# Two transformer layers mixing attention, retention and state-space heads, then feed-forward

A Trainium2 kernel in Tile, and a series of changes to it. Each change is traced through the code, then its result is given.

For each of two layers, `mixers` runs a state-space (SSD) loop over six heads, an attention loop over six heads and a retention loop over four heads, with `NQ` of 6 token tiles in layer 0 and 4 in layer 1. Projections of the input are written as generators by `tm_group`. Each step multiplies one token tile on the tensor engine into a PSUM tile, lets a `c_...` function evacuate it, usually into a DRAM tile such as `szd` or `qrd`, and yields. `run(fill, n)` advances a chain of these generators between the steps of the head loops, so the point at which a DRAM tile is written depends on how many steps have been run. Tags with a fixed number of slots (`wh`, `wl`, `pb`, `pc`, `n9` and others) hold the weights and intermediates, and the dependencies tracked on every tile, DRAM tiles included, order reads and writes as the code lists them.

## The inputs

The reference program's inputs, by name, type and shape:

~~~text
x: float32 [1, 512, 1024]
c: float32 [1, 1024]
ctx: float32 [1, 256, 1024]
c_ctx: float32 [1024]
w_mod: float32 [2, 1024, 6144]
b_mod: float32 [2, 6144]
norm_g: float32 [2, 4, 1024]
w_in: float32 [2, 1024, 2956]
w_out: float32 [2, 1024, 1024]
q_norm_g: float32 [2, 64]
k_norm_g: float32 [2, 64]
ret_decay_logit: float32 [2, 2, 4]
ret_gn_g: float32 [2, 256]
ret_gn_b: float32 [2, 256]
ssd_conv_w: float32 [2, 5, 896]
ssd_conv_b: float32 [2, 896]
ssd_dt_bias: float32 [2, 2, 6]
ssd_a_log: float32 [2, 2, 6]
ssd_d: float32 [2, 6]
ssd_norm_g: float32 [2, 384]
w_ff1: float32 [2, 1024, 4096]
w_ff2: float32 [2, 4096, 1024]
~~~

## The kernel

This version passes the check below. Parts that the changes do not touch are left out, as marked.

~~~python
from contextlib import ExitStack
import numpy as np
import concourse.bass as bass
import concourse.tile as tile
from concourse import mybir
from concourse._compat import with_exitstack
F32 = mybir.dt.float32
F32R = mybir.dt.float32r
F16 = mybir.dt.float16
I32 = mybir.dt.int32
BF16 = mybir.dt.bfloat16
AF = mybir.ActivationFunctionType
ALU = mybir.AluOpType
AX = mybir.AxisListType
PSUM = bass.MemoryType.PSUM
DRAM = bass.MemoryType.DRAM
D = 1024
SEQ = 512
CTX = 256
TOK = SEQ + CTX
DEPTH = 2
KC = D // 128
FF = 4 * D
GRID_W = 64
THETA = 10000.0
EPS = 1e-6
C_ID, C_TU, C_TL, C_COS, C_SIN, C_END = 0, 128, 256, 384, 640, 896
REL = 256
QA, KA, VA, QR, KR, VR, GR, Z0, XBC, DT0 = 0, 384, 512, 640, 896, 1152, 1408, 1664, 2048, 2944
R_B, R_G, R_CW, R_CB, R_SG, R_END = 0, 48, 80, 115, 122, 125
P_QG, P_KG, P_DTB, P_AL, P_RD, P_SD, P_END = 0, 64, 128, 140, 152, 160, 166
# ... lines 32 to 52 left out
def bc(ap, axis, n):
    a = ap.unsqueeze(axis)
    shape = list(a.shape)
    shape[axis] = n
    return a.broadcast_to(shape)
def run(gen, n=99):
    for _ in range(n):
        if next(gen, 0) == 0:
            break
# ... lines 62 to 91 left out
):
    nc = tc.nc
    V, S, G, T = nc.vector, nc.scalar, nc.gpsimd, nc.tensor
    def dump(name, ap):
        if dbg is not None and name in dbg:
            nc.sync.dma_start(dbg[name], ap)
    cp = ctx.enter_context(tc.tile_pool(name="cp", bufs=1))
    sm = ctx.enter_context(tc.tile_pool(name="sm", bufs=2))
    wp = ctx.enter_context(tc.tile_pool(name="wp", bufs=1))
    pp = ctx.enter_context(tc.tile_pool(name="pp", bufs=2, space=PSUM))
    dp = ctx.enter_context(tc.tile_pool(name="dp", bufs=1, space=DRAM))
    def pA(shape, name):
        return pp.tile(shape, F32, tag="pa", name=name)
    def pB(shape, name):
        return pp.tile(shape, F32, tag="pb", name=name)
    def pC(shape, name):
        return pp.tile(shape, F32, tag="pc", name=name)
    ident = cp.tile([128, 128], F32, name="ident")
    nc.sync.dma_start(ident, cst_d[:, C_ID : C_ID + 128])
    sel = cp.tile([128, 4], F32, name="sel")
# ... lines 112 to 115 left out
    for n in (2, 4):
        grp[n] = cp.tile([128, n], F32, name=f"grp{n}")
# ... lines 118 to 120 left out
    epsc = cp.tile([128, 1], F32, name="epsc")
    G.memset(epsc, EPS)
    onehot = cp.tile([128, 12], F32R, name="onehot")
    V.tensor_tensor(onehot, ident[:, 0:12], ident[:, 32:44], ALU.add)
    def transpose(o, i):
        T.transpose(o, i, ident[: i.shape[0], : i.shape[0]])
    def rsqrt(y, xin, n, use):
        h = sm.tile([128, n], F32, tag=f"rh_{use}", name="rq_h", bufs=2 if use in ("x", "qk") else 1)
        t = sm.tile([128, n], F32, tag=f"rt_{use}", name="rq_t", bufs=2 if use in ("x", "qk") else 1)
        i = t.bitcast(I32)
        V.tensor_single_scalar(i, xin.bitcast(I32), 1, ALU.arith_shift_right)
        V.tensor_scalar(y.bitcast(I32), i, -1.0, float(0x5F3759DF), ALU.mult, ALU.add)
        V.tensor_scalar(h, xin, -0.5, None, ALU.mult)
        for _ in range(3):
            if n == 1:
                V.scalar_tensor_tensor(t, y, h, y, ALU.mult, ALU.mult)
            else:
                V.tensor_tensor(t, y, y, ALU.mult)
                V.tensor_tensor(t, t, h, ALU.mult)
            V.scalar_tensor_tensor(y, t, 1.5, y, ALU.add, ALU.mult)
    def rsqrt_mean(y, ssum, use, D=D, n=1):
        h = sm.tile([128, n], F32, tag=f"mh_{use}", name="rm_h", bufs=3 if n == 1 else 1)
        t = sm.tile([128, n], F32, tag=f"mt_{use}", name="rm_t", bufs=3 if n == 1 else 1)
# ... lines 144 to 152 left out
    def softplus(y, xin, n):
        e = sm.tile([128, n], F32, tag="sp_e", name="sp_e", bufs=1)
        s = sm.tile([128, n], F32, tag="sp_s", name="sp_s", bufs=1)
        q = sm.tile([128, n], F32, tag="sp_q", name="sp_q", bufs=1)
# ... lines 157 to 168 left out
    def wraw(src, shape, name):
        r = wp.tile([128, 1024], F32, tag="wr", name=f"wr_{name}", bufs=3)
        v = r[:, : shape[1] * shape[2]].rearrange("p (a b) -> p a b", a=shape[1])
        for s_ap, c0, n0 in src:
            nc.sync.dma_start(v[:, :, c0 : c0 + n0], s_ap)
        return v
    def wunit(src, shape, name, lo_eng=None, pool=None):
        h = (pool or wp).tile([128, 2144 if pool is None else 2048], F32R, tag="wh", name=f"wh_{name}", bufs=2 if name[:2] == "o1" and pool else 1 if pool else 3)
        l = (pool or wp).tile([128, 2144 if pool is None else 2048], F32R, tag="wl", name=f"wl_{name}", bufs=2 if name[:2] == "o1" and pool else 1 if pool else 3)
# ... lines 178 to 187 left out
    def wcols(w, k0, cols):
        return lambda a0, an: [(krows(w, k0 + a0, an, c, n), o, n) for c, o, n in cols]
    def krows(w, k0, kn, c0, cn):
        return w[k0 * 128 : (k0 + kn) * 128, c0 : c0 + cn].rearrange("(k p) n -> p k n", p=128)
    crow = sm.tile([R_END, 128], F32, tag="prow", name="crow", bufs=1)[0:16]
# ... lines 193 to 196 left out
    craw = sm.tile([128, 16], F32, tag="craw", name="craw")
    cth = sm.tile([128, 16], F32, tag="cth", name="cth")
    S.activation(craw, cps, AF.Copy, scale=0.5)
    S.activation(cth, craw, AF.Tanh)
    csil = cp.tile([128, KC, 2], F32, name="csil")
    V.scalar_tensor_tensor(csil.rearrange("p k v -> p v k"), cth.rearrange("p (v k) -> p v k", v=2), 1.0,
                           craw.rearrange("p (v k) -> p v k", v=2), ALU.add, ALU.mult)
    chl = cp.tile([128, KC, 4], F32R, name="chl")
    V.tensor_copy(chl[:, :, 0:4:2], csil)
    V.tensor_tensor(chl[:, :, 1:4:2], csil, chl[:, :, 0:4:2].bitcast(F32), ALU.subtract)
    grow = [dp.tile([2, 2, D], F32, name=f"grow{l}") for l in range(DEPTH)]
    pcol = [cp.tile([128, R_END], F32, name=f"pcol{l}") for l in range(DEPTH)]
    abc = [cp.tile([128, 4, KC, 2], F32, name=f"abc{l}") for l in range(DEPTH)]
    def load_pcol(l):
        r = sm.tile([R_END, 128], F32, tag="prow", name=f"prow{l}", bufs=1)
# ... lines 212 to 224 left out
    def mod_cols(l, sec, q, nrow):
# ... lines 226 to 233 left out
        t = sm.tile([128, 2, 4], F32, tag="mc_t", name=f"mc{l}_{sec}")
# ... lines 235 to 239 left out
        else:
            u = sm.tile([128, 4, 4], F32, tag="mc_u", name=f"mu{l}_{sec}")
# ... lines 242 to 251 left out
        else:
# ... lines 253 to 255 left out
            r = sm.tile([R_END, 128], F32, tag="prow", name=f"grow{l}_{sec}", bufs=1)[:8]
# ... lines 257 to 318 left out
    def cond_cols(n):
        m = 128 // n
        K = D // m
        r = sm.tile([R_END, 128], F32, tag="prow", name="crow_g", bufs=1)
# ... lines 323 to 327 left out
        a = sm.tile([128, 2 * K], F32, tag=f"cg_a{n}", name="cg_a", bufs=1)
        t = sm.tile([128, 2 * K], F32, tag="cg_t", name="cg_t", bufs=1)
# ... lines 330 to 333 left out
    def mod_groups(secs, acc, cs):
        n = len(secs)
        m = 128 // n
        for k in range(D // m):
            if k % 2 == 0:
                r2 = wp.tile([128, 1024], F32, tag="wr", name=f"wr_mg{secs[0][0]}_{secs[0][1]}_{k}", bufs=3).rearrange(
# ... lines 340 to 355 left out
        r = sm.tile([128, 2, 4, n], F32, tag="mg_r", name=f"mg{secs[0][0]}_{secs[0][1]}", bufs=1)
# ... lines 357 to 360 left out
    def gate_row(pool, l, which, stream):
        g = pool.tile([128, D], F32, tag="gate", name=f"gr{l}{which}{stream}")
        nc.sync.dma_start(g, grow[l][which, stream].partition_broadcast(128))
        return g
    def norm_stat(src, junk, root=True):
        ss = sm.tile([128, 1], F32, tag="nss", name="nss", bufs=3)
        rs = sm.tile([128, 1], F32, tag="nrs", name="nrs", bufs=3)
# ... lines 368 to 374 left out
    def modulate(q, xv, tt, l, which, hT, lo_eng=None, ks=(0, KC), cut=KC // 2):
        st = 0 if tt < 4 else 1
        for k in range(*ks):
            A = abc[l][:, 2 * which, k, st : st + 1]
            B = abc[l][:, 2 * which + 1, k, st : st + 1]
# ... lines 380 to 399 left out
    def mm3(o, a, b, first, last):
        T.matmul(o, a[0], b[0], start=first, stop=False)
        T.matmul(o, a[0], b[1], start=False, stop=False)
        T.matmul(o, a[1], b[0], start=False, stop=last)
    xmid = [dp.tile([TOK, D], F32, name=f"xmid{l}") for l in range(DEPTH)]
    xend = dp.tile([TOK, D], F32, name="xend")
    def rows(ap, tt):
        return ap[tt * 128 : (tt + 1) * 128, :]
    def x_in(l, tt):
        if l == 0:
            return rows(x[0], tt) if tt < 4 else rows(xctx[0], tt - 4)
        return rows(xend, tt)
    def tiles(pool, name, n=6):
        return (pool.tile([128, n, KC, 128], F32R, tag="bigh", name=f"{name}_h"),
                pool.tile([128, n, KC, 128], F32R, tag="bigl", name=f"{name}_l"))
    def big(pool, name, ntok=TOK):
        return (pool.tile([128, KC, ntok], F32R, tag="bigh", name=f"{name}_h"),
                pool.tile([128, KC, ntok], F32R, tag="bigl", name=f"{name}_l"))
    def kv_unit(l):
        return wunit(wcols(w_in[l], 0, [(KA, 0, 256), (DT0, 256, 12)]), (128, 8, 268), f"kv{l}")
    def xbc_unit(l, js, eng=None):
        n = 128 * len(js)
        return wunit(wcols(w_in[l], 0, [(XBC + js[0] * 128, 0, n)]), (128, 8, n), f"xbc{l}{js[0]}", eng)
    def mixers(l, mp, hT, alloc_mix, kvw=None):
        wc = l < DEPTH - 1
        NQ = 6 if wc else 4
        NT = NQ * 128
        t3 = lambda shape, name, dt=F32: mp.tile(shape, dt, tag="t3", name=f"{name}{l}", bufs=4)
        u3 = lambda shape, name, dt=F32: mp.tile(shape, dt, tag="u3", name=f"{name}{l}", bufs=6)
        n9 = lambda shape, name, dt=F32: mp.tile(shape, dt, tag="n9", name=f"{name}{l}", bufs=2)
        m6 = lambda shape, name, dt=F32: mp.tile(shape, dt, tag="m6", name=f"{name}{l}", bufs=3)
        s1 = lambda shape, name, dt=F32: mp.tile(shape, dt, tag="s1", name=f"{name}{l}", bufs=3)
        par = pars[l]
        cst = mp.tile([128, C_END - C_TU], F32, tag="cst", name=f"cst{l}")
# ... lines 434 to 438 left out
        rel = mp.tile([128, REL], F32, tag="rel", name=f"rel{l}")
        nc.sync.dma_start(rel, rel_d)
        qad = dp.tile([TOK, 384], F32, name=f"qad{l}")
        kad = dp.tile([TOK, 128], F32, name=f"kad{l}")
        vad = dp.tile([TOK, 128], F32, name=f"vad{l}")
        qrd = dp.tile([TOK, 256], F32, name=f"qrd{l}")
        krd = dp.tile([TOK, 256], F32, name=f"krd{l}")
        vrd = dp.tile([TOK, 256], F32, name=f"vrd{l}")
        sgd = dp.tile([TOK, 256], F32, name=f"sgd{l}")
        szd = dp.tile([TOK, 384], F32, name=f"szd{l}")
        ssdd = dp.tile([TOK, 384], F32, name=f"ssdd{l}")
        attd = dp.tile([384, TOK], F32, name=f"attd{l}")
# ... lines 451 to 453 left out
        hh, hl = hT
        def tm_group(name, n, cols, nt, consume, banks=(pB,), us=None):
            us = us or [wunit(wcols(w_in[l], 4 * u, cols), (128, 4, n), f"{name}{l}{u}", G if name == "qa" else None) for u in range(2)]
            for tt in range(nt):
                q = banks[tt % len(banks)]([128, 512], f"{name}p{l}{tt}")
                for k in range(KC):
                    u, i = divmod(k, KC // len(us))
                    mm3(q[:, :n], (hh[:, tt, k, :], hl[:, tt, k, :]), (us[u][0][:, i, :], us[u][1][:, i, :]), k == 0, k == KC - 1)
                consume(tt, q)
                yield
        def stage(n, name):
            return mp.tile([128, 512], F32, tag="st", name=f"st_{name}{l}", bufs=3)[:, :n]
        def rope(st, t, nh):
            t2 = s1([128, 384], "rp")[:, : nh * 64]
            sv = sinv[:, t].rearrange("p (x d) -> p x d", x=2)
            G.tensor_tensor(v4(t2)[:, :, :, 0:16], v4(st)[:, :, :, 16:32], bc(sv[:, :, 0:16], 1, nh), ALU.mult)
            G.tensor_tensor(v4(t2)[:, :, :, 16:32], v4(st)[:, :, :, 0:16], bc(sv[:, :, 16:32], 1, nh), ALU.mult)
            G.tensor_tensor(v3(st), v3(st), bc(cosv[:, t], 1, nh), ALU.mult)
            G.tensor_tensor(st, st, t2, ALU.add)
        def qk_norm(q, st, t, nh, goff, ms=None):
            n = nh * 64
            late = ms is not None
            if not late:
                ms = sm.tile([128, 8], F32, tag="qk_m", name="qk_m")[:, :nh]
                rs = sm.tile([128, 8], F32, tag="qk_r", name="qk_r")[:, :nh]
# ... lines 479 to 489 left out
        dtr = cp.tile([128, 6, 12], F32, tag="dtr", name=f"dtr{l}")
        kvr = {}
        kvt = m6([128, 6, 256], "kvt")
        def c_kv(t, q):
            if t % 3 == 0 and l == 0:
                kvr[t // 3] = kvt[:, t : t + 3, :]
            elif t % 3 == 0:
                kvr[t // 3] = wp.tile([128, D], F32, tag="wr", name=f"kvr{l}{t}", bufs=3)[:, 0:768].rearrange(
                    "p (t c) -> p t c", t=3)
            S.activation(kvr[t // 3][:, t % 3, :], q[:, 0:256], AF.Copy)
            V.tensor_tensor(dtr[:, t, :], q[:, 256:268], par[:, P_DTB : P_DTB + 12], ALU.add)
# ... lines 501 to 505 left out
        def kv_post():
            for i in range(2):
# ... lines 508 to 511 left out
                ms = sm.tile([128, 3, 2], F32, tag="km", name=f"km{l}{i}")
                rs = sm.tile([128, 3, 2], F32, tag="kr", name=f"kr{l}{i}")
# ... lines 514 to 524 left out
        def mod_secs(*secs):
            if l == 0:
                for s in secs:
                    yield from (mod_whole if s in (6,7,8,9,) else mod_split)(0, s, lambda shape, name: mp.tile([128, 512], F32, tag="fcol", name=name)[: shape[0]])
        def chain(*gens):
            for g in gens:
                yield from g
        mods_gen = mod_secs(*range(4, 10))
        dtv = mp.tile([128, 6, 12], F32, tag="dtv", name=f"dtv{l}")
        la = mp.tile([128, 6, 12], F32, tag="la", name=f"la{l}")
        fcol = mp.tile([128, 512], F32, tag="fcol", name=f"fcol{l}")[:, :384].rearrange("p (t c) -> p t c", t=6)
        wst = mp.tile([128, 6, 12], F32, tag="wst", name=f"wst{l}")
        dec = mp.tile([128, 6, 12], F32, tag="dec", name=f"dec{l}")
        expf = mp.tile([128, 6, 12], F32, tag="expf", name=f"expf{l}")
        ncol = mp.tile([128, 6, 12], F32, tag="ncol", name=f"ncol{l}")
        frow = u3([128, TOK], "frow", F32R)
        def decays():
            softplus(dtv.rearrange("p a b -> p (a b)"), dtr.rearrange("p a b -> p (a b)"), 72)
            ea = sm.tile([128, 12], F32, tag="ea", name=f"ea{l}")
# ... lines 544 to 567 left out
        BT, CT = {}, {}
# ... lines 569 to 608 left out
        for js in ((3, 4), (5, 6), (0, 1), (2,)):
            h, lo = kvw[1] if js[0] == 3 and len(kvw) > 1 else xbc_unit(l, js)
            for i, j in enumerate(js):
                cwu[j] = (h[:, :, i * 128 : (i + 1) * 128], lo[:, :, i * 128 : (i + 1) * 128])
                conv_chunk(j)
                if j == 4:
                    kv_post()
                if j == 5:
                    decays()
        y_tok = n9([128, 6, 384], "y_tok")
        gfb = {}
        def ssd_mask(g):
            q = pA([128, 6, 128], f"G{l}{g}")
            for t in range(NQ):
                T.matmul(q[:, t, :], BT[g][:, tcol(t) : tcol(t) + 128], CT[g][:, tcol(t) : tcol(t) + 128], start=True, stop=True)
            gfb[g] = m6([128, 2, 6, 128], f"gfb{g}")
            V.tensor_tensor(gfb[g][:, 0, :NQ], q[:, :NQ], bc(triu, 1, NQ), ALU.mult)
            V.tensor_tensor(gfb[g][:, 1, :NQ], q[:, :NQ], gfb[g][:, 0, :NQ], ALU.subtract)
        mats = {}
        def ssd_head_a(h):
            g = h // 3
            gf = gfb[g]
            a = t3([128, 6, 128], f"a{h}")
            for d in range(2):
                r = 6 * d + h
                qf = pA([128, 6, 128], f"F{l}{h}{d}")
                qv = qf.rearrange("p a b -> p (a b)")
                oh = onehot[:, r : r + 1].broadcast_to([128, 128])
                T.matmul(qv[:, 0:512], oh, frow[:, 0:512], start=True, stop=True)
                if wc:
                    T.matmul(qv[:, 512:768], oh, frow[:, 512:768], start=True, stop=True)
                for t in range(NQ):
                    if d == 0:
                        S.activation(a[:, t, :], qf[:, t, :], AF.Identity, bias=ncol[:, t, r : r + 1])
                    else:
                        V.scalar_tensor_tensor(a[:, t, :], qf[:, t, :], ncol[:, t, r : r + 1], a[:, t, :], ALU.add, ALU.min)
            S.activation(a[:, :NQ], a[:, :NQ], AF.Exp)
            tb = t3([128, 6, 128], f"tb{h}")
            G.tensor_tensor(tb[:, :NQ], gf[:, 1, :NQ], bc(dtv[:, :NQ, 6 + h], 2, 128), ALU.mult)
            for t in range(NQ):
                V.scalar_tensor_tensor(tb[:, t, :], gf[:, 0, t, :], dtv[:, t, h : h + 1], tb[:, t, :], ALU.mult, ALU.add)
            G.tensor_tensor(tb[:, :NQ], tb[:, :NQ], a[:, :NQ], ALU.mult)
            mats[h] = tb
        def ssd_head_b(h):
            o = 64 * (h % 2)
            xc = slice((h // 2) * 128, (h // 2 + 1) * 128)
            for t0, t1 in ((0, 4), (4, 6))[: 2 if wc else 1]:
                q = pC([128, t1 - t0, 128], f"yi{l}{h}{t0}")
                for t in range(t0, t1):
                    T.matmul(q[:, t - t0, :], mats[h][:, t, :], xs_tok[:, t, xc], start=True, stop=True)
                yv = y_tok[:, t0:t1, h * 64 : (h + 1) * 64]
                V.tensor_tensor(yv, yv, q[:, :, o : o + 64], ALU.add)
        sst = [mp.tile([128, 6, 64], F32, tag=f"S{d}", name=f"S{l}{d}") for d in range(2)]
        orders = ([4, 5, 0, 1, 2, 3], [5, 4, 3, 2, 1, 0])
        def ssd_state(i):
            for d in range(2):
# ... lines 665 to 668 left out
                if i < 5:
                    vw = s1([128, 6, 64], "vw")
                    V.tensor_tensor(vw, v3(xs_tok[:, t]), bc(wst[:, t, hs], 2, 64), ALU.mult)
                if i > 0 and (wc or t < 4):
                    q = pC([128, 6, 64], f"in{l}{d}{i}")
                    for g in range(2):
                        T.matmul(f2(q[:, 3 * g : 3 * g + 3, :]), CT[g][:, tcol(t) : tcol(t) + 128],
                                 f2(st[:, 3 * g : 3 * g + 3, :]), start=True, stop=True)
                    yv = v3(y_tok[:, t])
                    for h in range(6):
                        V.scalar_tensor_tensor(yv[:, h, :], q[:, h, :], expf[:, t, 6 * d + h : 6 * d + h + 1], yv[:, h, :],
                                               ALU.mult, ALU.add)
                if i < 5:
                    q = pC([128, 6, 64], f"ds{l}{d}{i}")
                    for g in range(2):
                        T.matmul(f2(q[:, 3 * g : 3 * g + 3, :]), b_tok[:, t, g * 128 : (g + 1) * 128],
# ... lines 685 to 691 left out
        qss = mp.tile([128, 6, 6], F32, tag="qss", name=f"qss{l}")
        qrs = mp.tile([128, 6, 6], F32, tag="qrs", name=f"qrs{l}")
        G.memset(qss, 1.0)
        def c_qa(t, q):
            st = stage(384, f"qa{t}")
            qk_norm(q[:, 0:384], st, t, 6, P_QG, qss[:, t, :])
            nc.sync.dma_start(tv(qad)[:, t, :], st)
        def c_krv(t, q):
            st = stage(512, f"krv{t}")
            S.activation(st, q, AF.Copy)
            if t < 4:
                rope(st[:, 0:256], t, 4)
            nc.sync.dma_start(tv(krd)[:, t, :], st[:, 0:256])
            nc.sync.dma_start(tv(vrd)[:, t, :], st[:, 256:512])
        def c_qg(t, q):
            st = stage(512, f"qg{t}")
            th = s1([128, 384], f"th{t}")[:, 0:256]
            S.activation(st[:, 0:256], q[:, 0:256], AF.Copy)
            S.activation(th, q[:, 256:512], AF.Tanh, scale=0.5)
            S.activation(st[:, 256:512], q[:, 256:512], AF.Copy, scale=0.5)
            V.scalar_tensor_tensor(st[:, 256:512], th, 1.0, st[:, 256:512], ALU.add, ALU.mult)
            nc.sync.dma_start(tv(sgd)[:, t, :], st[:, 256:512])
            if t < 4:
                rope(st[:, 0:256], t, 4)
            nc.sync.dma_start(tv(qrd)[:, t, :], st[:, 0:256])
        def c_z(t, q):
            st = stage(384, f"zt{t}")
            hz = s1([128, 384], f"zh{t}")
            S.activation(st, q[:, 0:384], AF.Tanh, scale=0.5)
            S.activation(hz, q[:, 0:384], AF.Copy, scale=0.5)
            V.scalar_tensor_tensor(st, st, 1.0, hz, ALU.add, ALU.mult)
            nc.sync.dma_start(tv(szd)[:, t, :], st)
        krv = tm_group("krv", 512, [(KR, 0, 512)], 6, c_krv)
        z = tm_group("z", 384, [(Z0, 0, 384)], NQ, c_z)
        fill = chain(tm_group("qa", 384, [(QA, 0, 384)], NQ, c_qa), z if l == 0 else (next(krv) for _ in range(6)))
        ssd_mask(0)
        ssd_head_a(0)
        ssd_mask(1)
        nf = [1, 1, 1, 1, 1, 1, 1, 1, 1, 1, 1, 1] if wc else [1, 1, 1, 1, 1, 1, 1, 1, 1, 1, 1, 1]
        for h in range(6):
            run(fill, nf[2 * h])
            if h < 5:
                ssd_head_a(h + 1)
            run(fill, nf[2 * h + 1])
            ssd_state(h)
            if h == 0:
                for t in range(NQ):
                    (G, V)[t % 2].tensor_tensor(v3(y_tok[:, t]), v3(xs_tok[:, t]), bc(par[:, P_SD : P_SD + 6], 2, 64), ALU.mult)
            ssd_head_b(h)
        run(fill)
        def ssd_gate():
            ssq = sm.tile([128, 6], F32, tag="ssq", name=f"ssq{l}")
            rq = sm.tile([128, 6], F32, tag="rqs", name=f"rqs{l}")
            G.memset(ssq, 1.0)
            for t in range(NQ):
                sz = s1([128, 384], f"sz{t}")
                nc.sync.dma_start(sz, tv(szd)[:, t, :])
                yv = y_tok[:, t, :]
                G.tensor_tensor(yv, yv, sz, ALU.mult)
                S.activation(sz, yv, AF.Square, accum_out=ssq[:, t : t + 1])
            V.tensor_scalar(ssq, ssq, 1.0 / 384, EPS, ALU.mult, ALU.add)
            rsqrt(rq, ssq, 6, "ssd")
            for t in range(NQ):
                S.activation(y_tok[:, t, :], y_tok[:, t, :], AF.Copy, scale=rq[:, t : t + 1])
            nc.sync.dma_start(tv(ssdd, NQ), y_tok[:, :NQ, :])
        if l == 0:
            ssd_gate()
        def dup_T(d, h, nt, nm):
            dd = t3([128, 6, 2, 64], f"dd{nm}")
            for j in range(2):
                nc.sync.dma_start(dd[:, :nt, j, :], tv(d, nt)[:, :, h * 64 : (h + 1) * 64])
            q = pA([128, TOK], f"dT{nm}{l}")
            for t in range(nt):
                transpose(q[:, t * 128 : (t + 1) * 128], dd[:, t].rearrange("p a b -> p (a b)"))
            return q[:, : nt * 128]
        def stack_k(d, h, nm):
            q = dup_T(d, h, 6, f"k{nm}")
            k1 = u3([128, TOK], f"k1{nm}", F32R)
            S.activation(k1, q, AF.Copy, scale=0.125)
            V.scalar_tensor_tensor(k1[64:128], q[64:128], 0.125, k1[64:128].bitcast(F32), ALU.mult, ALU.subtract)
            return k1
        def split_q(d, h, nm):
            q = dup_T(d, h, NQ, f"q{nm}")
            qh = u3([128, TOK], f"qh{nm}", F32R)
            ql = u3([128, TOK], f"ql{nm}", F32R)
            S.activation(qh[:, :NT], q, AF.Copy)
            V.tensor_tensor(ql[:, :NT], q, qh[:, :NT].bitcast(F32), ALU.subtract)
            return qh, ql
        vraw = t3([128, 6, 128], "vraw")
        nc.sync.dma_start(vraw, tv(vad))
        vat = n9([128, 6, 2, 128], "vat", F32R)
        vr4 = vraw.rearrange("p t (h d) -> p t h d", d=64)
# ... lines 784 to 786 left out
        qsv = qss.rearrange("p a b -> p (a b)")
        V.tensor_scalar(qsv, qsv, 1.0 / 64, EPS, ALU.mult, ALU.add)
        rsqrt(qrs.rearrange("p a b -> p (a b)"), qsv, 36, "qa")
        def att_prep(h):
            if h % 3 == 0:
                ak[h // 3] = stack_k(kad, h // 3, f"a{h // 3}")
            aq[h] = split_q(qad, h, f"a{h}")
        def att_head(h):
            hk = h // 3
            k1 = ak[hk]
            qh, ql = aq[h]
            den = sm.tile([128, 6], F32, tag="den", name=f"den{l}{h}")
            mx = sm.tile([128, 6], F32, tag="mx", name=f"mx{l}{h}")
            odd = h % 2
            main, other = (slice(64, 128), slice(0, 64)) if odd else (slice(0, 64), slice(64, 128))
            for tp in range(NQ // 2):
                k0, nk = (0, 6) if tp < 2 else (4, 2)
                PT = [m6([128, 2, 3, 256], f"PT{h}{tp}{i}", F32R) for i in range(2 if nk == 6 else 1)]
                for t in (2 * tp, 2 * tp + 1):
                    qc = slice(t * 128, (t + 1) * 128)
                    q = pA([128, nk * 128], f"s{l}{h}{t}")
                    for b0 in range(0, nk * 128, 512):
                        b1 = min(b0 + 512, nk * 128)
                        kk = k1[:, k0 * 128 + b0 : k0 * 128 + b1]
                        T.matmul(q[:, b0:b1], qh[:, qc], kk, start=True, stop=False)
                        T.matmul(q[:, b0:b1], ql[:, qc], kk, start=False, stop=True)
                    V.tensor_reduce(mx[:, t : t + 1], q, AX.X, ALU.max, negate=True)
                    p = t3([128, nk, 128], f"P{h}{t}")
                    pf = p.rearrange("p a b -> p (a b)")
                    V.tensor_tensor(mx[:, t : t + 1], mx[:, t : t + 1], qrs[:, t, h : h + 1], ALU.mult)
                    S.activation(pf, q, AF.Exp, bias=mx[:, t : t + 1], scale=qrs[:, t, h : h + 1], accum_out=den[:, t : t + 1])
                    V.reciprocal(den[:, t : t + 1], den[:, t : t + 1])
                    if t % 2:
                        S.activation(pf, pf, AF.Copy, scale=den[:, t : t + 1])
                    else:
                        V.tensor_scalar(pf, pf, den[:, t : t + 1], None, ALU.mult)
                    dc = slice((t % 2) * 128, (t % 2 + 1) * 128)
                    for i in range(len(PT)):
                        n = min(nk, 3)
                        q2 = pC([128, n, 128], f"pt{l}{h}{t}{i}")
                        for kt in range(n):
                            transpose(q2[:, kt, :], p[:, 3 * i + kt, :])
                        S.activation(PT[i][:, 0, :n, dc], q2, AF.Copy)
                        V.tensor_tensor(PT[i][:, 1, :n, dc], q2, PT[i][:, 0, :n, dc].bitcast(F32), ALU.subtract)
                o = pC([128, 256], f"pv{l}{h}{tp}")
                for kt in range(nk):
                    for j in range(2):
                        T.matmul(o, vat[:, k0 + kt, hk, :], PT[kt // 3][:, j, kt % 3, :], start=kt == 0 and j == 0,
                                 stop=kt == nk - 1 and j == 1)
                f = s1([128, 256], f"fo{h}{tp}")[main]
                S.activation(f, o[other], AF.Copy)
                V.tensor_tensor(f, f, o[main], ALU.add)
                nc.sync.dma_start(attd[h * 64 : (h + 1) * 64, tp * 256 : (tp + 1) * 256], f)
                yield
        lg = sm.tile([128, 8], F32, tag="lg", name=f"lg{l}")
        ng = sm.tile([128, 8], F32, tag="ng", name=f"ng{l}")
        nlg = sm.tile([128, 8], F32, tag="nlg", name=f"nlg{l}")
        lgc = sm.tile([128, 4], F32, tag="lgc", name=f"lgc{l}", bufs=1)
        g128 = sm.tile([128, 4], F32, tag="g128", name=f"g128{l}", bufs=1)
        kwt = sm.tile([128, 4, 2], F32, tag="kwt", name=f"kwt{l}", bufs=1)
# ... lines 847 to 850 left out
        V.tensor_copy(lgc[64:128], lg[64:128, 4:8])
        S.activation(g128, lgc, AF.Exp, scale=128.0)
        V.tensor_scalar(kwt[:, :, 0], lg[:, 0:4], rel[:, 127:128], None, ALU.mult)
        V.tensor_scalar(kwt[:, :, 1], nlg[:, 4:8], rel[:, 0:1], None, ALU.mult)
# ... lines 855 to 857 left out
        def ret_decay(h):
            W = n9([128, 2304], f"W{h}")
            V.tensor_scalar(W[:, 256:384], rel[:, 0:128], nlg[:, 4 + h : 5 + h], None, ALU.mult)
            V.scalar_tensor_tensor(W[:, 0:128], rel[:, 0:128], lg[:, h : h + 1], W[:, 256:384], ALU.mult, ALU.min)
            S.activation(W[:, 0:128], W[:, 0:128], AF.Exp)
            S.activation(W[:, 128:256], rel[:, 128:256], AF.Exp, scale=lgc[:, h : h + 1])
            rw[h] = W
        def ret_prep(h):
            W = rw[h]
            dup = [t3([128, 6, 2, 64], f"dd{i}r{h}") for i in "kq"]
            for dd, d, nt in ((dup[0], krd, 6), (dup[1], qrd, NQ)):
                for j in range(2):
                    nc.sync.dma_start(dd[:, :nt, j, :], tv(d, nt)[:, :, h * 64 : (h + 1) * 64])
            kw = W[:, 1152:1920].rearrange("p (t x d) -> p t x d", t=6, x=2)
            G.tensor_tensor(kw, dup[0], bc(bc(kwt[:, h], 1, 6), 3, 64), ALU.mult)
# ... lines 873 to 879 left out
            q2 = u3([128, TOK], f"q2{h}")
            S.activation(kT[:, :NT], ps[0][0:64, :NT], AF.Copy, scale=0.125)
            S.activation(qT[:, :NT], ps[1][0:64, :NT], AF.Copy)
            t128 = lambda ap: ap[:, :NT].rearrange("p (t c) -> p t c", c=128)
# ... lines 884 to 886 left out
        def ret_head(h):
            kT, kw = rk[h]
            qT, q2 = rqq[h]
            W = rw[h]
# ... lines 891 to 894 left out
            R = W[:, 384:1152].rearrange("p (t c) -> p t c", t=6)
            for t0, t1 in ((0, 4), (4, 6))[: 2 if wc else 1]:
                q = pC([128, t1 - t0, 128], f"rs{l}{h}{t0}")
                for t in range(t0, t1):
                    ts = slice(t * 128, (t + 1) * 128)
                    T.matmul(q[:, t - t0], kT[:, ts], qT[:, ts], start=True, stop=True)
                V.tensor_tensor(R[:, t0:t1], q, bc(W[:, 0:128], 1, t1 - t0), ALU.mult)
            ds = pC([128, 6, 64], f"rd{l}{h}")
            for t in range(6):
                T.matmul(ds[:, t], kw[:, t].rearrange("p a b -> p (a b)"), v[:, t], start=True, stop=True)
            yield
            st = mp.tile([128, 6, 64], F32, tag=f"S{h % 2}", name=f"rst{l}{h}")
# ... lines 907 to 916 left out
            yield
            y = pB([128, 6, 64], f"ry{l}{h}")
            for t in range(NQ):
                T.matmul(y[:, t], R[:, t], v[:, t], start=True, stop=False)
# ... lines 921 to 924 left out
            var = sm.tile([128, 6], F32, tag="var", name=f"var{l}{h}")[:, :NQ]
            rs = sm.tile([128, 6], F32, tag="grs", name=f"grs{l}{h}")[:, :NQ]
            S.activation(sq, y[:, :NQ], AF.Square)
            V.tensor_reduce(var, sq, AX.X, ALU.add)
            if True and h == 3:
                rsqrt_mean(rs, var, "gn", 64, NQ)
            else:
                V.tensor_scalar(var, var, 1.0 / 64, EPS, ALU.mult, ALU.add)
                rsqrt(rs, var, NQ, "gn")
            d = ry[pr][:, :NQ, h % 2, :]
            V.tensor_tensor(d, y[:, :NQ], bc(rs, 2, 64), ALU.mult)
# ... lines 936 to 939 left out
        def ret_gain(h):
            hs = slice(h * 64, (h + 1) * 64)
            gb = s1([128, 2, 64], f"gb{h}")
            for i, ap in enumerate((ret_gn_g[l], ret_gn_b[l])):
                nc.sync.dma_start(gb[:, i], ap[hs].partition_broadcast(128))
            a, b = (ryt[h % 2][:, c : c + 384].rearrange("p (t d) -> p t d", d=64)[:, :NQ] for c in (768, 1152))
            nc.sync.dma_start(a, tv(sgd, NQ)[:, :, hs])
            G.tensor_tensor(b, a, bc(gb[:, 1], 1, NQ), ALU.mult)
            G.tensor_tensor(a, a, bc(gb[:, 0], 1, NQ), ALU.mult)
            gs[h] = (a, b)
        def centre_v(h):
            v = vrr[:, :, h * 64 : (h + 1) * 64]
            mu = sm.tile([128, 6], F32, tag="mu", name=f"mu{l}{h}")
            V.tensor_reduce(mu, v, AX.X, ALU.add)
            V.tensor_scalar(mu, mu, 1.0 / 64, None, ALU.mult)
            V.tensor_tensor(v, v, bc(mu, 2, 64), ALU.subtract)
        def put(kc, q, scale=None, lo_eng=None):
            hi = mh[:, kc, :NT]
            S.activation(hi, q, AF.Copy, scale=1.0 if scale is None else scale)
            if scale is None:
                (lo_eng or V).tensor_tensor(ml[:, kc, :NT], q, hi.bitcast(F32), ALU.subtract)
            else:
                V.scalar_tensor_tensor(ml[:, kc, :NT], q, scale, hi.bitcast(F32), ALU.mult, ALU.subtract)
        def put_tok(kc, f):
            q = pA([128, TOK], f"sT{l}{kc}")
            for t in range(NQ):
                transpose(q[:, t * 128 : (t + 1) * 128], f[:, t, :])
            put(kc, q[:, :NT], None if kc < 5 else pcol[l][:, R_SG + kc - 5 : R_SG + kc - 4])
        def put_ssd(j):
            f = t3([128, 6, 128], f"fr{j}")
            nc.sync.dma_start(f[:, :NQ], tv(ssdd, NQ)[:, :, j * 128 : (j + 1) * 128])
            put_tok(5 + j, f)
        def put_att(j):
            f = t3([128, TOK], f"fa{j}")
            nc.sync.dma_start(f[:, :NT], attd[j * 128 : (j + 1) * 128, :NT])
            put(j, f[:, :NT], None, G)
        qg = tm_group("qg", 512, [(QR, 0, 256), (GR, 256, 256)], NQ, c_qg)
        fill = chain(krv, qg, mods_gen) if l == 0 else chain(z, krv, qg)
        att_prep(0)
        for h in range(6):
            if h < 5:
                att_prep(h + 1)
            else:
                ret_decay(0)
            for i, _ in enumerate(att_head(h)):
                run(fill, 1)
                if l and h * 2 + i == 5:
                    ssd_gate()
        mixT = alloc_mix()
        mh, ml = mixT
        vrr = m6([128, 6, 256], "vrr")
        nc.sync.dma_start(vrr, tv(vrd))
        ret_prep(0)
        centre_v(0)
# ... lines 994 to 997 left out
        for h in range(4):
            if h == (3, 2)[l] and l in (0,1,):
                wpre = wout_units(l, (0,))
            if h == (3, 3)[l] and wpre:
                wo = wout_begin(l, mixT, wpre, 6)
            if h < 3:
                ret_decay(h + 1)
                ret_prep(h + 1)
                centre_v(h + 1)
            for i, _ in enumerate(ret_head(h)):
                run(fill, 5)
                if i == 1:
                    ret_gain(h)
                if i in (0,2) and puts:
                    puts.pop(0)()
                run(wo, 2)
        run(fill)
        run(wo)
        return mixT, wpre
    WO_ORDER = [5, 6, 7, 0, 1, 2, 3, 4]
    def wout_unit(l, half, u, pool=None):
        return wunit(wcols(w_out[l], 4 * u, [(half * 512, 0, 512)]), (128, 4, 512), f"o{l}{half}{u}", None, pool)
    def wout_units(l, halves):
        us = {(half, u): wout_unit(l, half, u) for half in halves for u in ((1, 0) if half == 0 else (1,))}
        return us, [None, None], [0, 0]
    def wout_part(mixT, us, q, half, k, cols, first, last):
        mh, ml = mixT
        h, lo = us[half, k // 4]
        mm3(q, (mh[:, k, cols], ml[:, k, cols]), (h[:, k % 4, :], lo[:, k % 4, :]), first, last)
# ... lines 1027 to 1036 left out
    def wout_phase(l, cpool, mixT, h2T):
        NQ = 6 if l < DEPTH - 1 else 4
        mixT, wpre = mixT
        us, q0, done = wpre or ({}, [None, None], [0, 0])
        for half in range(2):
            for u in (1, 0):
                if (half, u) not in us:
                    us[half, u] = wout_unit(l, half, u, cpool if half == 1 and (u == 0 or l == 1) else None)
        for tt in range(NQ):
            cols = slice(tt * 128, (tt + 1) * 128)
# ... lines 1047 to 1050 left out
            for half in range(2):
                d = done[half] if tt == 0 else 0
                q.append(q0[half] if tt == 0 and q0[0] is not None else (pB, pC)[tt % 2]([128, 512], f"op{l}{half}{tt}"))
                for i in range(d, KC):
                    wout_part(mixT, us, q[half], half, WO_ORDER[i], cols, i == 0, i == KC - 1)
            last = tt == NQ - 1
            if last:
                pre = ff_begin(l, h2T)
            sandwich(cpool, q, g1, x_in(l, tt), rows(xmid[l], tt), tt, l, 1, h2T, V, 2, pC if last else None)
        for i in range(2, len(pre[1])):
            ff1_part(pre[1][i], h2T, pre[0][i // 2], i % 2, 0, 256)
        return pre
    def sandwich(pool, o, gate, xsrc, xdst, tt, nl, nwhich, hT, eng, bufs=2, half_bank=None, geng=None):
        xt = pool.tile([128, D], F32, tag="xt", name="xt", bufs=bufs)
        t = pool.tile([128, D], F32, tag="tt", name="tt", bufs=bufs)
        nc.sync.dma_start(xt, xsrc)
        geng = geng or V
        junk = pool.tile([128, 512], F32, tag="junk", name="junk", bufs=2)
        ss = sm.tile([128, 2], F32, tag="oss", name="oss", bufs=3)
        rs = sm.tile([128, 1], F32, tag="ors", name="ors", bufs=3)
        hv = (slice(0, 512), slice(512, 1024))
        for j in range(2):
            S.activation(junk, o[j], AF.Square, accum_out=ss[:, j : j + 1])
        for j in range(2):
            geng.tensor_tensor(t[:, hv[j]], o[j], gate[:, hv[j]], ALU.mult)
        V.tensor_tensor(ss[:, 0:1], ss[:, 0:1], ss[:, 1:2], ALU.add)
        rsqrt_mean(rs, ss[:, 0:1], "o")
        for cs in hv if hT is None and tt == SEQ // 128 - 1 else (slice(0, D),):
            V.scalar_tensor_tensor(xt[:, cs], t[:, cs], rs, xt[:, cs], ALU.mult, ALU.add)
            nc.sync.dma_start(xdst[:, cs], xt[:, cs])
        if hT is not None:
            norm_tile(xt, t, tt, nl, nwhich, hT, eng, half_bank)
    def load_w1(l, b, v, eng=None):
        return wunit(wcols(w_ff1[l], 0, [(b * 512 + v * 256, 0, 256)]), (128, 8, 256), f"f{l}{b}{v}", eng)
    def ff1_part(q, h2T, w, fc, t0, t1):
        hh, hl = h2T
        wh, wl = w
        fs = slice(fc * 128, (fc + 1) * 128)
        ts = slice(t0 // 128, t1 // 128)
        qv = q[:, t0:t1].rearrange("p (t c) -> p t c", c=128)
        for k in range(KC):
            mm3(qv, (wh[:, k, fs], wl[:, k, fs]), (hh[:, ts, k, :], hl[:, ts, k, :]), k == 0, k == KC - 1)
# ... lines 1093 to 1105 left out
    def ff_phase(l, fp, h2T, pre, alloc_next):
        wc = l < DEPTH - 1
        NQ = 6 if wc else 4
        NT = NQ * 128
        kvw = []
        acc = [fp.tile([128, D], F32, tag="acc", name=f"acc{l}{t}", bufs=NQ) for t in range(NQ)]
        NB = FF // 512
        w1, qpre = pre
        secs = [[(0, 10), (0, 11)]] + [[(1, s + i) for i in range(4)] for s in range(0, 12, 4)] if wc else []
        ga = lambda m, s: fp.tile([128, 2, 512], F32, tag="ga", name=f"ga{m}_{s}", bufs=2)
        cs = {n: cond_cols(n) for n in (2, 4)} if wc else None
        mods_gen = (y for s in secs for y in mod_groups(s, ga(*s[0]), cs[len(s)]))
        for b in range(NB):
# ... lines 1119 to 1121 left out
            for v in range(2):
                w = (w1[v] if v < len(w1) else load_w1(l, 0, 1)) if b == 0 else w1 if v == 0 else load_w1(l, b, 1)
                for fc in range(2):
# ... lines 1125 to 1132 left out
                    uh = fp.tile([128, NT], F32R, tag="uh", name=f"uh{l}", bufs=4)
                    ul = fp.tile([128, NT], F32R, tag="ul", name=f"ul{l}", bufs=4)
                    r = fp.tile([128, D], F32, tag="xt", name=f"r{l}", bufs=3)[:, :NT]
# ... lines 1136 to 1183 left out
    def load_par(l):
        pars[l] = cp.tile([128, P_END], F32, tag="par", name=f"par{l}")
# ... lines 1186 to 1194 left out
    def start(mp, hT):
        raws = [lambda name, tag=tag, n=n: mp.tile([128, 776], F32, tag=tag, name=name, bufs=n)[:, :512]
                for tag, n in (("u3", 6), ("t3", 4))]
        acc = mp.tile([128, 1536], F32, tag="m6", name="acc_m", bufs=3)[:, :1024].rearrange("p (s n) -> p s n", s=2)
        def weave(a, b):
            for _ in a:
                next(b, None)
                yield
            yield from b
        row = lambda shape, name: mp.tile([128, 512], F32, tag="fcol", name=name)[: shape[0]]
        def gens():
            yield from mod_exact(0, 0, raws[0], row)
            yield from weave(mod_exact(0, 2, raws[0], row), mod_sums(0, 1, acc, raws[1]))
            yield from mod_exact(0, 3, raws[1], row)
        gemv = gens()
        kvw = []
        big9 = [mp.tile([128, 2304], F32, tag="n9", name=f"x9{i}", bufs=2) for i in range(2)]
        big6 = [mp.tile([128, 1536], F32, tag="m6", name=f"x6{i}", bufs=3) for i in range(2)]
        xT = [b[:, o : o + D] for b, o in ((big9[0], 0), (big9[0], D), (big9[1], 0), (big9[1], D), (big6[0], 0), (big6[1], 0))]
        ss = sm.tile([128, 6], F32, tag="xss", name="xss", bufs=1)
        rs = sm.tile([128, 6], F32, tag="xrs", name="xrs", bufs=1)
# ... lines 1216 to 1245 left out
    L = ExitStack()
    pa = L.enter_context(tc.tile_pool(name="pa", bufs=1))
    hT = tiles(pa, "h0")
    with tc.tile_pool(name="m0", bufs=1, side="right") as mp:
# ... lines 1250 to 1252 left out
    R = ExitStack()
    pr = R.enter_context(tc.tile_pool(name="pr", bufs=1, side="right"))
    h2T = tiles(pr, "h20")
    with tc.tile_pool(name="c0", bufs=1) as cpool:
# ... lines 1257 to 1260 left out
    with tc.tile_pool(name="f0", bufs=1) as fp:
        hT, kvw = ff_phase(0, fp, h2T, pre, lambda: tiles(pr, "h1"))
    dump("h1", hT[0].bitcast(F32))
    with tc.tile_pool(name="m1", bufs=1) as mp:
        mixT = mixers(1, mp, hT, lambda: big(pr, "mix1", SEQ), kvw)
    dump("mix1", mixT[0][0].bitcast(F32))
    L = ExitStack()
    pa = L.enter_context(tc.tile_pool(name="pa1", bufs=1))
    h2T = tiles(pa, "h21", 4)
    with tc.tile_pool(name="c1", bufs=1) as cpool:
        pre = wout_phase(1, cpool, mixT, h2T)
    R.close()
    with tc.tile_pool(name="f1", bufs=1, side="right") as fp:
        ff_phase(1, fp, h2T, pre, None)
    L.close()
_INS = ["x", "c", "ctx", "c_ctx", "w_mod", "b_mod", "norm_g", "w_in", "w_out", "q_norm_g", "k_norm_g",
        "ret_decay_logit", "ret_gn_g", "ret_gn_b", "ssd_conv_w", "ssd_conv_b", "ssd_dt_bias", "ssd_a_log",
        "ssd_d", "ssd_norm_g", "w_ff1", "w_ff2"]
def kernel(**inputs):
# ... lines 1280 to 1286 left out
    aps = [nc.dram_tensor(n, a.shape, mybir.dt.from_np(a.dtype), kind="ExternalInput").ap() for n, a in arrays.items()]
    o = nc.dram_tensor("out_0_dram", (1, SEQ, D), F32, kind="ExternalOutput").ap()
# ... lines 1289 to 1293 left out
~~~

## The check

Each version is built for the chip and then run in the instruction-level simulator with its race detector on. The run must end, and the outputs must be finite and agree with the reference within bounds. A version can fail by a data race (a PSUM bank conflict among them), a semaphore race, a deadlock, NaN or inf, wrong values, a read of memory that it has not written, or a refusal by the build. The simulator fills memory that was never written with NaN and refuses most reads of bytes that still belong to an earlier tile. Tile gives a tile its slot at its first write; tiles of one tag take their slots in the order in which the code first writes them, while other ready work may be reordered; a deadlock over slots is found when the kernel is built.

## Change 1, to the kernel above

~~~diff
--- before.py
+++ after.py
@@ -721,9 +721,7 @@
             S.activation(hz, q[:, 0:384], AF.Copy, scale=0.5)
             V.scalar_tensor_tensor(st, st, 1.0, hz, ALU.add, ALU.mult)
             nc.sync.dma_start(tv(szd)[:, t, :], st)
-        krv = tm_group("krv", 512, [(KR, 0, 512)], 6, c_krv)
-        z = tm_group("z", 384, [(Z0, 0, 384)], NQ, c_z)
-        fill = chain(tm_group("qa", 384, [(QA, 0, 384)], NQ, c_qa), z if l == 0 else (next(krv) for _ in range(6)))
+        fill = chain(tm_group("qa", 384, [(QA, 0, 384)], NQ, c_qa), tm_group("z", 384, [(Z0, 0, 384)], NQ, c_z))
         ssd_mask(0)
         ssd_head_a(0)
         ssd_mask(1)
@@ -973,8 +971,8 @@
             f = t3([128, TOK], f"fa{j}")
             nc.sync.dma_start(f[:, :NT], attd[j * 128 : (j + 1) * 128, :NT])
             put(j, f[:, :NT], None, G)
-        qg = tm_group("qg", 512, [(QR, 0, 256), (GR, 256, 256)], NQ, c_qg)
-        fill = chain(krv, qg, mods_gen) if l == 0 else chain(z, krv, qg)
+        fill = chain(tm_group("krv", 512, [(KR, 0, 512)], 6, c_krv, (pB, pC)),
+                     tm_group("qg", 512, [(QR, 0, 256), (GR, 256, 256)], NQ, c_qg), mods_gen)
         att_prep(0)
         for h in range(6):
             if h < 5:
~~~

The change fills the SSD loop with `qa` and `z` in both layers, and fills the attention loop with `krv`, now alternating between `pB` and `pC`, then `qg` and `mods_gen`. Two things are to be checked: whether each `krv` tile in `pC` can be released in turn with the `pC` tiles of `att_head`, and whether `krd`, `vrd` and `qrd` are fully written before the retention code loads them.

Tag `pc` has two slots, one bank each. With `banks` set to `(pB, pC)`, `krv` tiles 1, 3 and 5 use `pC` as `[128, 512]` F32, which is 2048 bytes, exactly one bank. One step writes such a tile with 8 times 3 matmuls, `c_krv` reads it with `S.activation(st, q, AF.Copy)`, and only then does the generator yield. `run(fill, 1)` stands at the `yield` of `att_head`, after `V.tensor_tensor(f, f, o[main], ALU.add)` has read `o` for the last time. In code order the `pC` lifetimes of `krv` and `att_head` therefore never overlap, and each slot wait points to earlier work.

`att_head` yields `NQ // 2` times for each of six heads: 18 steps in layer 0 and 12 in layer 1. `krv` takes 6 and `qg` takes `NQ`, so 12 of 18 and 10 of 12. The load of `vrr` and `ret_prep(0)` stand after the loop, and the dependency on each DRAM tile makes the loads wait for the stores. The SSD loop's 12 steps likewise cover `qa` and `z`, 6 + 6 or 4 + 4, before `ssd_gate` loads `szd`.

Verdict: it passes the check.

Result: the version passed the check.

## Change 2, to the kernel above

~~~diff
--- before.py
+++ after.py
@@ -973,8 +973,8 @@
             f = t3([128, TOK], f"fa{j}")
             nc.sync.dma_start(f[:, :NT], attd[j * 128 : (j + 1) * 128, :NT])
             put(j, f[:, :NT], None, G)
-        qg = tm_group("qg", 512, [(QR, 0, 256), (GR, 256, 256)], NQ, c_qg)
-        fill = chain(krv, qg, mods_gen) if l == 0 else chain(z, krv, qg)
+        fill = chain(tm_group("krv", 512, [(KR, 0, 512)], 6, c_krv, (pB, pC)),
+                     tm_group("qg", 512, [(QR, 0, 256), (GR, 256, 256)], NQ, c_qg), mods_gen)
         att_prep(0)
         for h in range(6):
             if h < 5:
~~~

The change rebuilds the attention loop's `fill` in both layers as a new `krv` group over `pB` and `pC`, then `qg` and `mods_gen`, leaving the SSD loop's `fill` as it was. Two things are to be checked: whether `szd` is written in each layer before `ssd_gate` loads it, and whether every write of `krd` and `vrd` is ordered before the retention loads.

`c_z` stores `szd`, and it runs only when the generator `z` is advanced. In layer 0 the SSD loop's `fill` holds `qa` and `z`, 6 + 6 tiles over 12 steps, so `szd0` is complete before `ssd_gate`. In layer 1 that `fill` takes the other branch, `(next(krv) for _ in range(6))`, and `z` is created without being advanced. The attention loop's new `fill` chains a fresh `krv` group, `qg` and `mods_gen`; `z` is absent.

After step 6 of layer 1, at `h` of 2 and `i` of 1, `ssd_gate` issues `nc.sync.dma_start(sz, tv(szd)[:, t, :])`. Its first 128 by 384 block of `szd1` was never written, so all of that block is NaN in the simulator. On a chip it would be whatever DRAM held, and `G.tensor_tensor(yv, yv, sz, ALU.mult)` would spoil `y_tok`.

`krd` and `vrd` hold. Layer 1 writes them twice with the same values, first in the SSD loop and then in steps 1 to 6 of the attention loop. Both writes precede the `vrr` load and `ret_prep(0)` in the code, and the tile dependencies order them.

Verdict: it produces NaN or inf.

Result: the version produced NaN or inf.

~~~text
NonfiniteError: szd1_9766 has 49152 nan elements, 100%
~~~

## Change 3, on top of change 1

~~~diff
--- before.py
+++ after.py
@@ -979,10 +979,8 @@
                 att_prep(h + 1)
             else:
                 ret_decay(0)
-            for i, _ in enumerate(att_head(h)):
+            for _ in att_head(h):
                 run(fill, 1)
-                if l and h * 2 + i == 5:
-                    ssd_gate()
         mixT = alloc_mix()
         mh, ml = mixT
         vrr = m6([128, 6, 256], "vrr")
~~~

The change removes from the attention loop the conditional call of `ssd_gate` and the step counter that selected it. Two things are to be checked: whether `y_tok` has its last reader before `ret_decay(0)` takes a slot of tag `n9`, and whether `ssdd` is written in each layer before `put_ssd` loads it.

Tag `n9` has two slots. `y_tok` takes one, `vat` the other, and the `W` of `ret_decay(0)`, called at `h` of 5, is the next to need one. In layer 0 `ssd_gate` runs directly after the SSD loop and ends with its store from `y_tok`. In layer 1, with the call gone, the printed accesses end with `ssd_head_b(5)` and its `V.tensor_tensor(yv, yv, q[:, :, o : o + 64], ALU.add)`. Both stand before `ret_decay(0)`, so the slot is free in time and this place holds.

The store `nc.sync.dma_start(tv(ssdd, NQ), y_tok[:, :NQ, :])` is inside `ssd_gate`. The call under `if l == 0:` remains; the removed lines, guarded by `if l and h * 2 + i == 5:`, were layer 1's call. In layer 1 the function is now defined but not called. Each layer has its own tile, `name=f"ssdd{l}"`, so layer 0's store does not fill `ssdd1`.

`put_ssd(j)` in layer 1 then loads a block of 128 partitions by 4 tiles by 128 columns of `ssdd1`, none of it written. In the simulator the whole block is NaN; on a chip, stale DRAM would reach `mh` and `ml`.

Verdict: it produces NaN or inf.

Result: the version produced NaN or inf.

~~~text
NonfiniteError: ssdd1_9767 has 65536 nan elements, 100%
~~~

## Change 4, to the kernel above

~~~diff
--- before.py
+++ after.py
@@ -723,7 +723,7 @@
             nc.sync.dma_start(tv(szd)[:, t, :], st)
         krv = tm_group("krv", 512, [(KR, 0, 512)], 6, c_krv)
         z = tm_group("z", 384, [(Z0, 0, 384)], NQ, c_z)
-        fill = chain(tm_group("qa", 384, [(QA, 0, 384)], NQ, c_qa), z if l == 0 else (next(krv) for _ in range(6)))
+        fill = chain(tm_group("qa", 384, [(QA, 0, 384)], NQ, c_qa), z if l == 0 else (next(krv) for _ in range(0)))
         ssd_mask(0)
         ssd_head_a(0)
         ssd_mask(1)
~~~

The change makes the second layer's SSD loop advance `krv` by no tiles instead of six, so that all of `krv` runs between `z` and `qg` in the later `fill`. Two things are to be checked: whether `qrd` is written for all `NQ` tiles before `ret_prep(0)` loads it, and whether `szd` is complete before `ssd_gate` loads it.

Layer 1 has `NQ` of 4. With `range(0)` its SSD loop runs only the four `qa` tiles, and the attention loop's `chain(z, krv, qg)` needs 4 + 6 + 4 = 14 steps. `att_head` yields `NQ // 2`, that is 2, times for each of six heads, so `run(fill, 1)` is called 12 times. Steps 1 to 4 run `z`, steps 5 to 10 run `krv`, and steps 11 and 12 run `qg` tiles 0 and 1. After the loop `ret_prep(0)` loads `tv(d, nt)[:, :, h * 64 : (h + 1) * 64]` from `qrd` with `nt` of 4. The stores of tiles 2 and 3 come from `run(fill, 5)` in the retention loop, later in the code. A dependency orders accesses as the code lists them, so the load does not wait for them. Half of what it reads from `qrd1` was never written; on a chip it would be stale DRAM.

`szd` is in order: `z` stores its fourth tile in step 4, and `ssd_gate` runs after step 6, at `h` of 2 and `i` of 1. The break is therefore at the load of `qrd1`.

Verdict: it produces NaN or inf.

Result: the version produced NaN or inf.

~~~text
NonfiniteError: qrd1_9762 has 16384 nan elements, 50%
~~~

## Change 5, to the kernel above

~~~diff
--- before.py
+++ after.py
@@ -723,7 +723,7 @@
             nc.sync.dma_start(tv(szd)[:, t, :], st)
         krv = tm_group("krv", 512, [(KR, 0, 512)], 6, c_krv)
         z = tm_group("z", 384, [(Z0, 0, 384)], NQ, c_z)
-        fill = chain(tm_group("qa", 384, [(QA, 0, 384)], NQ, c_qa), z if l == 0 else (next(krv) for _ in range(6)))
+        fill = chain(tm_group("qa", 384, [(QA, 0, 384)], NQ, c_qa), z if l == 0 else (next(krv) for _ in range(3)))
         ssd_mask(0)
         ssd_head_a(0)
         ssd_mask(1)
~~~

The change makes the second layer's SSD loop advance `krv` by three tiles instead of six, leaving the other three to run after `z` in the later `fill`. Two things are to be checked: whether the `wh` and `wl` slots suffice for the weight units of `krv` and `z` together, and whether `qrd` is complete before `ret_prep(0)` loads it.

`wunit` without a pool gives tags `wh` and `wl` three slots each. `tm_group` creates two units at its first step, and every tile reads both: `us[0]` for `k` 0 to 3 and `us[1]` for `k` 4 to 7. In layer 1 the SSD loop now stops `krv` after three tiles, so its two units hold two `wh` slots until `krv` tiles 3 to 5 have read them. The attention loop then starts `z`; its unit 0 takes the third slot and unit 1 waits.

`z` tiles 0 and 1 can do `k` 0 to 3, which occupies both slots of `pb`, and then need unit 1. Tag `pb` is first written in code order: `z` tiles 2 and 3, then `krv` tile 3. So `krv` tile 3 waits for a `pb` slot, the `pb` slots wait for `z` unit 1, and `z` unit 1 waits for a `wh` slot. The `krv` units release theirs only after `krv` tile 5, and `z` unit 0 only after `z` tile 3. The circle is closed.

The step count for `qrd` would suffice: 4 + 3 + 4 = 11 of 12. The build stops on the slots.

Verdict: it deadlocks.

Result: the version deadlocked.

~~~text
DeadlockException: Deadlock detected!
Tile wh_z11_11369 (needed by I-11373, InstActivation from kernel.py::185) is waiting for a slot of tag 'wh' of pool 'wp' (bufs=3); all of that tag's slots are held by wh_krv10_10847, wh_krv11_10857, wh_z10_11359.
Tile wr_qg10_2_12151 (needed by I-12152, InstDMACopy from kernel.py::173) is waiting for a slot of tag 'wr' of pool 'wp' (bufs=3); all of that tag's slots are held by wr_qg10_0_12146, wr_z11_0_11371, wr_z11_2_11375.
Tile zp12_11585 (needed by I-11586, InstMatmult from kernel.py::401) is waiting for a slot of tag 'pb' of pool 'pp' (bufs=2); all of that tag's slots are held by zp10_11379, zp11_11475.
Tile W01_12426 (needed by I-12430, InstActivation from kernel.py::863) is waiting for a slot of tag 'n9' of pool 'm1' (bufs=2); all of that tag's slots are held by vat1_11196, y_tok1_10544.
[cut]
~~~

## Change 6, on top of change 1

~~~diff
--- before.py
+++ after.py
@@ -737,23 +737,20 @@
                     (G, V)[t % 2].tensor_tensor(v3(y_tok[:, t]), v3(xs_tok[:, t]), bc(par[:, P_SD : P_SD + 6], 2, 64), ALU.mult)
             ssd_head_b(h)
         run(fill)
-        def ssd_gate():
-            ssq = sm.tile([128, 6], F32, tag="ssq", name=f"ssq{l}")
-            rq = sm.tile([128, 6], F32, tag="rqs", name=f"rqs{l}")
-            G.memset(ssq, 1.0)
-            for t in range(NQ):
-                sz = s1([128, 384], f"sz{t}")
-                nc.sync.dma_start(sz, tv(szd)[:, t, :])
-                yv = y_tok[:, t, :]
-                G.tensor_tensor(yv, yv, sz, ALU.mult)
-                S.activation(sz, yv, AF.Square, accum_out=ssq[:, t : t + 1])
-            V.tensor_scalar(ssq, ssq, 1.0 / 384, EPS, ALU.mult, ALU.add)
-            rsqrt(rq, ssq, 6, "ssd")
-            for t in range(NQ):
-                S.activation(y_tok[:, t, :], y_tok[:, t, :], AF.Copy, scale=rq[:, t : t + 1])
-            nc.sync.dma_start(tv(ssdd, NQ), y_tok[:, :NQ, :])
-        if l == 0:
-            ssd_gate()
+        ssq = sm.tile([128, 6], F32, tag="ssq", name=f"ssq{l}")
+        rq = sm.tile([128, 6], F32, tag="rqs", name=f"rqs{l}")
+        G.memset(ssq, 1.0)
+        for t in range(NQ):
+            sz = s1([128, 384], f"sz{t}")
+            nc.sync.dma_start(sz, tv(szd)[:, t, :])
+            yv = y_tok[:, t, :]
+            G.tensor_tensor(yv, yv, sz, ALU.mult)
+            S.activation(sz, yv, AF.Square, accum_out=ssq[:, t : t + 1])
+        V.tensor_scalar(ssq, ssq, 1.0 / 384, EPS, ALU.mult, ALU.add)
+        rsqrt(rq, ssq, 6, "ssd")
+        for t in range(NQ):
+            S.activation(y_tok[:, t, :], y_tok[:, t, :], AF.Copy, scale=rq[:, t : t + 1])
+        nc.sync.dma_start(tv(ssdd, NQ), y_tok[:, :NQ, :])
         def dup_T(d, h, nt, nm):
             dd = t3([128, 6, 2, 64], f"dd{nm}")
             for j in range(2):
@@ -979,10 +976,8 @@
                 att_prep(h + 1)
             else:
                 ret_decay(0)
-            for i, _ in enumerate(att_head(h)):
+            for _ in att_head(h):
                 run(fill, 1)
-                if l and h * 2 + i == 5:
-                    ssd_gate()
         mixT = alloc_mix()
         mh, ml = mixT
         vrr = m6([128, 6, 256], "vrr")
~~~

The change inlines the body of `ssd_gate` directly after the SSD loop's `run(fill)` for both layers, and removes the later call from the attention loop. Two things are to be checked: whether every `szd` tile below `NQ` is stored before the inlined code loads it, and whether `y_tok` has received all its SSD contributions before it is scaled and stored to `ssdd`.

In the version it starts from, the SSD loop's `fill` is `qa` followed by `z`, each over `NQ` tiles. Six heads call `run(fill, ...)` twice with a count of 1, giving 12 steps: 6 + 6 tiles in layer 0, and 4 + 4 in layer 1. `c_z` issues its store to `tv(szd)[:, t, :]` before the step yields. The inlined loop stands after the final `run(fill)` and loads `t` below `NQ` only, so every block it reads has a store earlier in the code, and the dependency on `szd` makes the load wait for it.

`y_tok` is set from `xs_tok` and the `P_SD` columns at `h` of 0. `ssd_state(h)` adds to it only for `i > 0`, and `ssd_head_b(h)` adds each head's 64 columns. The last of these, `ssd_state(5)` and `ssd_head_b(5)`, precede the inlined multiply by `sz`, the scaling by `rq` and the store to `ssdd`; tile dependencies keep that order. `G.memset(ssq, 1.0)` leaves the two unused columns of layer 1 finite. `ssdd` is stored in both layers before `put_ssd` loads it.

Verdict: it passes the check.

Result: the version passed the check.
